# A change to a kernel

A Trainium2 kernel in raw Bass. Each change is traced through the code before it is run; then its result is given, and at the end why.

## The inputs

From the reference program:

~~~python
D_MODEL = 1024
BATCH = 1
SEQ = 256
DEPTH = 2
N_MEM = 256
EPS = 1e-6
A_WIDTH = 512
CONV_WIDTH = 3
POOL_WINDOWS = (2, 4, 8, 16)
POOL_GROUP = 128
B_WIDTH = 512
C_HEADS = 8
C_LATENT = 128
C_HEAD_DIM = 64
IDX_HEADS = 8
IDX_DIM = 64
DSA_TOPK_MAX = 256
Q_BLOCK = 128
REL_BUCKETS = 32
REL_MAX_DIST = 128
D_HEADS = 4
D_KEY = 128
D_VAL = 128
CHUNK = 64
X_HEADS = 4
X_HEAD_DIM = 256
N_KEYS = 128
N_EXPERTS = 16384
PEER_HEADS = 8
PEER_QDIM = 256
PEER_HALF = 128
PEER_TOPK = 16
PEER_BLOCK = 128
EVEN_SPLITS = (512, 512, 512, 512)
ODD_SPLITS = (1024, 128, 512, 64, 8, 512, 512, 512, 512)
EVEN_IN = 2048
ODD_IN = 3784
MIX_WIDTH = 1024
BLOCK = 128
MLA_HEADS = 8
MLA_Q_LORA = 256
MLA_KV_LORA = 128
MLA_NOPE = 64
MLA_ROPE = 32
MLA_V = 64
ROPE_BASE = 10000.0
DIL_HEADS = 8
DIL_HEAD_DIM = 64
DIL_PATTERNS = ((128, 1), (512, 4), (2048, 16))
SWA_Q_HEADS = 16
SWA_KV_HEADS = 2
SWA_HEAD_DIM = 64
SWA_WINDOW = 128
D_FF = -(-8 * D_MODEL // (3 * 256)) * 256
N_ODD = DEPTH // 2
def setup_inputs(seed=0):
    out = dict(first_inputs(seed))
    for name, value in second_inputs(seed + 1).items():
        if name != "x":
            out[name + "_2"] = value
    return out
def setup_inputs(seed=0):
    import zlib
    import numpy as np
    out = dict(_drawn_inputs(seed))
    spreads = {}
    factors = {'even_pool_scale': 2.901,
     'odd_kv_norm': 8.0,
     'odd_hg_norm': 6.684,
     'mem_norm': 5.988,
     'xattn_norm': 7.456,
     'peer_norm': 4.487,
     'e_q_norm_2': 7.498,
     'e_kv_norm_2': 4.002,
     'ffn_norm_2': 2.745,
     'o_sinks_2': 3.558}
    for name, (base, spread) in spreads.items():
        noise = np.random.default_rng([zlib.crc32(name.encode()), seed]).standard_normal(out[name].shape)
        drawn = base * np.exp(spread * noise) if base else spread * noise
        out[name] = __import__('jax').numpy.asarray(drawn.astype(out[name].dtype))
    for name, factor in factors.items():
        out[name] = (out[name] * factor).astype(out[name].dtype)
    return out
~~~

## The kernel

This version passes the check below. Parts that the changes do not touch are left out, as marked.

~~~python
from contextlib import ExitStack
import concourse.bass as bass
from concourse import mybir
import numpy as np
P = 128
T = 256
NT = T // P
D = 1024
DC = D // P
EPS = 1e-6
BLK = 1024
SLOTS = 2
NBUF = 4
BANKS = 4
ALL_BANKS = 8
FAR = -3.0e38
GONE = -3.3e38
NEG = -1.0e30
N_KEYS = 128
KTOP = 16
PH = 8
DSA_TOPK = 64
D_FF = 2816
FC = D_FF // P
LEVELS = (1, 2, 4, 8, 16, 32, 64, 128)
# ... lines 26 to 28 left out
ALU = mybir.AluOpType
ACT = mybir.ActivationFunctionType
AX = mybir.AxisListType
VECS = [("mix_norm", 16), ("xattn_norm", 16), ("peer_norm", 16), ("mem_norm", 8), ("final_norm", 8),
# ... lines 33 to 39 left out
NVEC = _n
CST = {"ident": 0, "ones": 128, "iota": 256}
NCST = 384
NORMS = [("mix0", DC, "mix_norm", 0), ("mem", DC, "mem_norm", 0), ("x0", DC, "xattn_norm", 0),
# ... lines 44 to 47 left out
NORM_NO = {n[0]: i for i, n in enumerate(NORMS)}
ADDS = {"mix0": "even_out", "x0": "x0o", "peer0": None, "mix1": "odd_out", "x1": "x1o", "peer1": None,
        "mix2": "e_out", "ffn0": "ffn0d", "mix3": "o_out", "ffn1": "ffn1d"}
def attention_items(kind):
    heads = {"x0": 4, "x1": 4, "dsa": 8, "mla": 16, "swa": 16}[kind]
    return [(h, tt) for h in range(heads) for tt in range(NT)]
ATT_LAG_PT, ATT_LAG_O = 2, 5
DEEP = 4
def plan_groups():
    groups, blocks = [], []
    def g(key, reader):
        groups.append((key, reader))
    def lin(name, n, reader, per=1):
        for m in range(n):
            g((name, m), reader)
            for b in range(per):
                blocks.append(((name, m, b), (name, m)))
    def att(kind, reader):
        items = attention_items(kind)
        for i in range(len(items) + ATT_LAG_O):
            if i < len(items):
                g((kind, "S", i), reader)
            if 0 <= i - ATT_LAG_PT < len(items):
                g((kind, "PT", i - ATT_LAG_PT), "act")
            if 0 <= i - ATT_LAG_O < len(items):
                g((kind, "O", i - ATT_LAG_O), "dve")
        for tt in range(NT):
            for half in range(2):
                g((kind, "OT", tt, half), "both")
    def norm(name):
        g(("norm", name), "act")
    def keys_values(l):
        x = f"x{l}"
        lin(x + "k", 8, "act")
        if l == 0:
            norm(x)
        for hh in range(2):
            for tt in range(NT):
                g((x + "v", hh, tt), "act")
            for kp in range(4):
                blocks.append(((x + "v", hh, kp), (x + "v", hh, NT - 1)))
    def cross(l):
        x = f"x{l}"
        if l == 0:
            keys_values(0)
        else:
            norm(x)
        lin(x + "q", 8, "act")
        att(x, "act")
        lin(x + "o", 8, "dve")
# ... lines 98 to 106 left out
                for f in range(2):
                    g((p + "s", tt, b, f), "act")
        if l == 0:
            keys_values(1)
        for tt in range(NT):
            g((p + "slotT", tt), "act")
        for q in range(T // 4):
            g((p + "G", q), "act")
        for n in range(N_KEYS):
            g((p + "U", n), "act")
            blocks.append(((p + "u", n), (p + "U", n)))
            blocks.append(((p + "v", n), ("peer", l, n)))
    norm("mix0")
    for m in range(16):
        g(("even_in", m), "act")
        blocks.append((("even_in", m, 0), ("even_in", m)))
        if m == 7:
            norm("mem")
    blocks.append((("pool",), ("pool", 3)))
    for j in range(4):
        g(("pool", j), "both")
    lin("even_out", 8, "dve")
    cross(0)
    peer(0)
    norm("mix1")
# ... lines 132 to 136 left out
    for tt in range(NT):
# ... lines 138 to 140 left out
    for tt in range(NT):
        g(("iw", tt), "dve")
    g(("ckvT",), "act")
    for tt in range(NT):
# ... lines 145 to 148 left out
        for half in range(2):
# ... lines 150 to 171 left out
    for tt in range(NT):
# ... lines 173 to 184 left out
    for tt in range(NT):
# ... lines 186 to 188 left out
    def ffn(l):
        norm(f"ffn{l}")
        for m in range(FC):
            g((f"ffn{l}gu", m, 0), "act")
            g((f"ffn{l}gu", m, 1), "dve")
            for b in range(2):
                blocks.append(((f"ffn{l}gu", m, b), (f"ffn{l}gu", m, b)))
        lin(f"ffn{l}d", 8, "dve", per=3)
# ... lines 197 to 200 left out
    for tt in range(NT):
# ... lines 202 to 209 left out
def build_stacks(nc, x, mem, vecs, cst, w_stream, iw_w, sinks, rel_bias, c_cnt, c_neg, c_masks, c_bucket,
                 c_rope, c_dil, c_swa, out):
    groups, blocks = plan_groups()
    NO = {key: n for n, (key, _) in enumerate(groups)}
    BNO = {key: n for n, (key, _) in enumerate(blocks)}
    reader = ["dve" if r == "both" else r for _, r in groups]
    both_no = {key: n for n, key in enumerate(key for key, r in groups if r == "both")}
    assert len(NO) == len(groups) and len(BNO) == len(blocks)
    seen, rank = {"act": 0, "dve": 0}, []
    for r in reader:
        seen[r] += 1
        rank.append(seen[r])
    bank_of, before, holder, turn = [], [], {}, 0
    for n, (key, _) in enumerate(groups):
        looped = key[0] in ("peer0G", "peer0U", "peer1G", "peer1U")
        turn = key[1] % BANKS if looped else 0 if groups[n - 1][0][0] in ("peer0U", "peer1U") else turn
        bank_of.append(turn)
        before.append(holder.get(turn))
        holder[turn] = n
        turn = (turn + 1) % ALL_BANKS
    with ExitStack() as ctx:
        def sb(name, shape, dt=F32):
            return ctx.enter_context(nc.sbuf_tensor(name, shape, dt))
        def sem(name):
            return ctx.enter_context(nc.semaphore(name))
        def stage(*wanted):
            with ExitStack() as scope:
                held = [scope.enter_context(nc.sbuf_tensor(name, [P] + list(shape), dt)) for name, shape, dt in wanted]
                return [t[tuple([slice(None)] * (len(w[1]) + 1))] for t, w in zip(held, wanted)]
        AR = 32768 - DC * T
        h = stage(("h_before", [AR], F32), ("h", [DC, T], F32))[1]
        (gates,) = stage(("gates", [N_KEYS, T], F32))
        (h_back,) = stage(("h_back", [DC, T], F32))
        MEM0, ATT0 = AR - 2 * DC * T, AR - 2 * DC * T - 9344
        _, memH, memL = stage(("mem_before", [MEM0], F32), ("memH", [DC, T], F32R), ("memL", [DC, T], F32R))
        _, att_L, att_P, att_PT, att_O, att_OTH, att_OTL = stage(
            ("att_before", [ATT0], F32), ("att_L", [DEEP, 258], F32), ("att_P", [DEEP, 258], F32),
            ("att_PT", [DEEP, 256], F32), ("att_O", [2, 1024], F32), ("att_OTH", [8, 256], F32R),
            ("att_OTL", [8, 256], F32R))
        ev_pv, ev_u, ev_c, ev_b, ev_cu, ev_z, ev_s0, ev_s1, ev_s2, ev_s3, ev_pool, ev_cnt, ycat, poolH, poolL, \
            ycatH, ycatL, mem_raw = stage(
                ("ev_pv", [4, 272], F32), ("ev_u", [4, 256], F32), ("ev_c", [4, 256], F32), ("ev_b", [4, 256], F32),
                ("ev_cu", [4, 258], F32), ("ev_z", [4, 256], F32), ("ev_s0", [4, 272], F32), ("ev_s1", [4, 272], F32),
                ("ev_s2", [4, 272], F32), ("ev_s3", [4, 272], F32), ("ev_pool", [4, 256], F32),
                ("ev_cnt", [4, 256], F32), ("ycat", [4, 256], F32), ("poolH", [4, 256], F32R),
# ... lines 255 to 282 left out
                ("ml_kB", [4, 256], F32), ("ml_vB", [2, 512], F32),
                ("ml_nH", [3, 256], F32R), ("ml_nL", [3, 256], F32R), ("ml_q", [8, 256], F32),
                ("ml_k", [8, 256], F32), ("ml_vA", [2, 512], F32), ("ml_rope", [2, 256], F32),
                ("ml_t", [2, 256], F32), ("ml_neg", [2, 256], F32), ("ml_dil", [16, 256], F32),
                ("ml_nf", [3, 256], F32))
        sw_q, sw_k, sw_v, sw_bias = stage(("sw_q", [8, 256], F32), ("sw_k", [256], F32), ("sw_v", [2, 128], F32),
                                          ("sw_bias", [32, 256], F32))
        ff_s, ff_f, ff_aH, ff_aL = stage(("ff_s", [2, 256], F32), ("ff_f", [2, 256], F32),
                                         ("ff_aH", [FC, 256], F32R), ("ff_aL", [FC, 256], F32R))
        sb("arena", [P, 32768])
        (sq,) = stage(("sq", [DC, T], F32))
        (onehot,) = stage(("onehot", [16, P], F32))
        gact, wf, wgtH, wgtL = stage(("gact", [2, T], F32), ("wf", [2, T], F32), ("wgtH", [2, T], F32R),
                                     ("wgtL", [2, T], F32R))
        sb("shared", [P, DC * T])
        hnH, hnL = sb("hnH", [P, DC, T], F32R), sb("hnL", [P, DC, T], F32R)
        ring = sb("ring", [P, SLOTS, 2 * BLK])
        wH, wL = sb("wH", [P, NBUF, BLK], F32R), sb("wL", [P, NBUF, BLK], F32R)
        root_sb = sb("root", [P, T])
        eps = sb("eps", [P, 1])
        vec = sb("vec", [P, NVEC])
        con = sb("con", [P, NCST])
        iww = sb("iww", [P, DC, 8])
        snk = sb("snk", [P, 16])
        rb = sb("rb", [32, 8])
# ... lines 308 to 310 left out
        psum = [ctx.enter_context(nc.psum_tensor(f"bank{i}", [P, 512], F32)) for i in range(ALL_BANKS)]
        psacc = psum[BANKS:]
        relb_dram = nc.dram_tensor("relb_rows", [P, 8, 512], F32, kind="Internal").ap()
        h_dram = nc.dram_tensor("h_parked", [2, P, DC, T], F32, kind="Internal").ap()
        x1k_dram = nc.dram_tensor("x1k_parked", [P, 8, T], F32, kind="Internal").ap()
        x1v_dram = nc.dram_tensor("x1v_parked", [P, 2, 1024], F32, kind="Internal").ap()
        FULL = slice(None)
        hn, memn, pr_q, wgt = (hnH, hnL), (memH, memL), (pr_qH, pr_qL), (wgtH, wgtL)
        ident, ones, iota = con[:, 0:128], con[:, 128:256], con[:, 256:384]
        def V(name, c):
            return vec[:, VOFF[name] + c:VOFF[name] + c + 1]
        def spread(ap, axis, n):
            u = ap.unsqueeze(axis)
            shape = list(u.shape)
            shape[axis] = n
            return u.broadcast_to(shape)
        group_done = sem("group_done")
        read_by = {"act": sem("read_by_act"), "dve": sem("read_by_dve")}
        bank_high = sem("bank_high")
        slot_in = [sem(f"slot_in{i}") for i in range(SLOTS)]
        w_high, w_low = sem("w_high"), sem("w_low")
        v_done = sem("v_done")
        values, highs = sem("values"), sem("highs")
        sq_done, hn_done, h_ready = sem("sq_done"), sem("hn_done"), sem("h_ready")
        chain_v, chain_a = sem("chain_v"), sem("chain_a")
        x_in, mem_in, con_in, cst_in, cnt_in, odd_in_s, rb_in, ml_in, sw_in = [
            sem(n) for n in ("x_in", "mem_in", "tables_in", "small_weights_in", "cnt_in", "odd_consts_in", "relb_in", "mla_consts_in",
                             "swa_bias_in")]
        h_parked, h_back_in, kv_back_in = [sem(n) for n in ("h_parked", "h_back_in", "x1_kv_back_in")]
        kv_parked = [sem(f"x1_kv_parked{i}") for i in range(2)]
        zero_done, ev_y, pooled = sem("zero_done"), sem("ev_y"), sem("pooled")
        att_logits, att_probs = sem("att_logits"), sem("att_probs")
        tops, exps, picks = sem("tops"), sem("exps"), sem("picks")
        onehots, weighted, wgt_high, wgt_low = [sem(n) for n in ("onehots", "weighted", "wgt_high", "wgt_low")]
        rows_out = sem("relb_rows_out")
        lb_max, lb_exp = sem("lb_max"), sem("lb_exp")
        hg_sig, hg_ln, hg_diff, hg_exp, hg_prod = [sem(n) for n in ("hg_sig", "hg_ln", "hg_diff", "hg_exp", "hg_prod")]
        ho_sq_s, silu_s, hg_y = sem("ho_squares"), sem("hg_silu"), sem("hg_y")
        ckv_sq_s, ckvn_s, rel_used = sem("ckv_sq"), sem("ckvn"), sem("rel_used")
        cq_sq_s, mla_n, mla_qk, ff_low = sem("cq_sq"), sem("mla_normed"), sem("mla_qk"), sem("ff_low")
        eps_set, sink_set = sem("eps_set"), sem("sink_set")
        out_done = sem("out_done")
        def freed_by(b):
            return blocks[b][1]
        def last_read(b):
            key = freed_by(b)
            return NO[(f"peer{key[1]}U", min(key[2] + 1, N_KEYS - 1))] if key[0] == "peer" else NO[key]
        def split_high(eng, b, i=None):
            eng.wait_ge(slot_in[b // 2 % SLOTS], 16 * (b // 4 + 1) if i is None else i * 32 + 16 * (b // 4 + 1))
            if b >= NBUF:
                key = freed_by(b - NBUF if i is None else b - NBUF + 8)
                back = 0 if i is None else i * 4 - 4
                if key[0] == "peer":
                    eng.wait_ge(v_done, back + (key[1] * N_KEYS + key[2] + 1))
                else:
                    eng.wait_ge(group_done, back + (NO[key] + 1))
            eng.activation(wH[:, b % NBUF, :], raw(b), ACT.Copy).then_inc(w_high, 1)
        pools = [range(BNO[(f"peer{l}q", 8, 0)], BNO[(f"peer{l}u", 0)] + NBUF) for l in range(2)]
        def split_low(eng, b, i=None):
            if i is None and any(b in (r.start, r.stop) for r in pools):
                eng.wait_ge(w_low, b)
            eng.wait_ge(w_high, b + 1 if i is None else i * 8 + (b + 1))
            eng.tensor_tensor(wL[:, b % NBUF, :], raw(b), wH[:, b % NBUF, :].bitcast(F32),
                              ALU.subtract).then_inc(w_low, 1)
        def raw(b):
            return ring[:, b // 2 % SLOTS, b % 2 * BLK:(b % 2 + 1) * BLK]
        fed = {}
        def feed(eng, n):
            if id(eng) not in fed:
                return
            nxt, split, own = fed[id(eng)]
            while nxt < len(blocks) and (nxt < NBUF or last_read(nxt - NBUF) < n):
                if own(nxt):
                    split(eng, nxt)
                nxt += 1
            fed[id(eng)][0] = nxt
        def read_of(eng, key):
            n = NO[key]
            feed(eng, n)
            eng.wait_ge(read_by[reader[n]], rank[n])
        def filled(eng, key):
            feed(eng, NO[key])
            eng.wait_ge(group_done, NO[key] + 1)
            return psum[bank_of[NO[key]]]
        att_base, probs_base, _b, _q = {}, {}, 0, 0
# ... lines 396 to 399 left out
        def att_span(kind, tt):
            return T if kind in ("x0", "x1") else (tt + 1) * P
        ATT_SCALE = {"x0": 256 ** -0.5, "x1": 256 ** -0.5, "dsa": 128 ** -0.5, "swa": 64 ** -0.5}
        def att_scale(kind, hd):
            if kind == "mla":
                return 96 ** -0.5 if hd < 8 else 64 ** -0.5
            return ATT_SCALE[kind]
        def att_bias(kind, hd, tt):
            if kind == "dsa":
                return od_relb[:, tt * 8 + hd, :]
            if kind == "mla":
                return ml_neg[:, tt, :] if hd < 8 else ml_dil[:, (hd - 8) * 2 + tt, :]
            return sw_bias[:, hd * 2 + tt, :]
        ATT_V = {"x0": 256, "x1": 256, "dsa": 128, "mla": 64, "swa": 64}
        def probs_done(eng, kind, j):
            if kind in ("x0", "x1"):
                read_of(eng, (kind, "S", j))
            else:
                feed(eng, NO[(kind, "S", j)])
                eng.wait_ge(att_probs, probs_base[kind] + j + 1)
        def added(eng, name, c=DC - 1):
            if name in ("peer0", "peer1"):
                feed(eng, NO[(name + "U", N_KEYS - 1)] + 1)
                eng.wait_ge(h_ready, DC * int(name[4]) + c + 1)
            else:
                read_of(eng, (ADDS[name], c))
        block = ctx.enter_context(nc.Block())
        @block.sync
        def _(sp):
            npairs = len(blocks) // 2
            assert npairs % SLOTS == 0
            sp.dma_start(h, x).then_inc(x_in, 16)
            sp.dma_start(con[:, :], cst).then_inc(con_in, 16)
            sp.dma_start(vec[:, :], vecs).then_inc(con_in, 16)
            for p in range(SLOTS):
                sp.dma_start(ring[:, p, :], w_stream[p]).then_inc(slot_in[p], 16)
# ... lines 436 to 440 left out
            for c in range(0, DC, 2):
                sp.wait_ge(hn_done, DC * NORM_NO["final2"] + c + 2)
                sp.dma_start(out[:, c:c + 2, :], sq[:, c:c + 2, :]).then_inc(out_done, 16)
            sp.wait_ge(out_done, 16 * DC // 2)
        @block.gpsimd
        def _(pool):
# ... lines 447 to 454 left out
            def park(l):
                pool.wait_ge(read_by["dve"], rank[NO[(f"x{l}o", DC - 1)]])
                pool.dma_start(h_dram[l], h).then_inc(h_parked, 16)
                fed[id(pool)] = [pools[l].start, split_low, lambda b: b in pools[l]]
# ... lines 459 to 472 left out
                pool.wait_ge(h_parked, 16 * (l + 1))
                pool.wait_ge(weighted, l * N_KEYS + DC)
                pool.dma_start(h_back, h_dram[l]).then_inc(h_back_in, 16)
            park(0)
            added(pool, "peer0")
# ... lines 478 to 491 left out
            for tt in range(NT):
                src = bass.AP(tensor=relb_dram.tensor, offset=T - 1 - tt * P, ap=[[8 * 512 - 1, P], [512, 8], [1, T]])
                pool.dma_start(od_relb[:, tt * 8:(tt + 1) * 8, :], src).then_inc(rb_in, 16)
            pool.wait_ge(group_done, NO[("dsa", "OT", NT - 1, 1)] + 1)
            for buf in kv_parked:
                pool.wait_ge(buf, 16 * 6)
# ... lines 498 to 507 left out
        def _(pe):
            at = [0]
            stands = [0]
            def bank(key):
                n = NO[key]
                assert n == at[0], (key, n, at[0])
                at[0] += 1
                reused(n)
                return psum[bank_of[n]]
            def reused(n):
                if before[n] is not None:
                    pe.wait_ge(read_by[reader[before[n]]], rank[before[n]])
            def w(key):
                b = BNO[key]
                if b >= stands[0]:
                    stands[0] = b + 1
                    pe.wait_ge(w_low, b + 1)
                return wH[:, b % NBUF, :], wL[:, b % NBUF, :]
            def product(dst, left, right, start, stop):
                (lh, ll), (rh, rl) = left, right
                pe.matmul(dst, lh, rh, start=start, stop=False, skip_group_check=True)
                pe.matmul(dst, lh, rl, start=False, stop=False, skip_group_check=True)
                return pe.matmul(dst, ll, rh, start=False, stop=stop, skip_group_check=True)
            def both(pair, *ix):
                return pair[0][ix], pair[1][ix]
            def norm(name, parts, ready, base):
                ps = bank(name)
                for c, part in enumerate(parts):
                    pe.wait_ge(ready, base + c + 1)
                    last = pe.matmul(ps[:, 0:T], ones, part, start=(c == 0), stop=(c == len(parts) - 1))
                last.then_inc(group_done, 1)
            def rms(name):
                i = NORM_NO[name]
                norm(("norm", name), [sq[:, c, :] for c in range(DC)], sq_done, DC * i)
            def normed(name, c):
                pe.wait_ge(hn_done, DC * NORM_NO[name] + c + 1)
            def lin(name, ms, src, nk=DC, per=1, width=P, rows=T, first=None):
                for m in ms:
                    ps = bank((name, m))
                    for k in range(nk):
                        blk = w((name, m, k // 8))
                        if first is not None and m == ms[0]:
                            first(k)
                        last = product(ps[0:width, 0:T], both(blk, FULL, slice(k % 8 * width, (k % 8 + 1) * width)),
                                       both(src, FULL, k), k == 0, k == nk - 1)
                    last.then_inc(group_done, 1)
            def token_major(keys, wkeys, src, cols=512):
                for tt, key in enumerate(keys):
                    ps = bank(key)
                    for k in range(DC):
                        per = DC // len(wkeys)
                        rhs = both(w(wkeys[k // per]), FULL, slice(k % per * cols, (k % per + 1) * cols))
                        last = product(ps[:, 0:cols], both(src, FULL, k, slice(tt * P, (tt + 1) * P)), rhs,
                                       k == 0, k == DC - 1)
                    last.then_inc(group_done, 1)
# ... lines 563 to 602 left out
            def keys_values(l):
                x = f"x{l}"
                lin(x + "k", range(8), memn)
                if l == 0:
                    rms(x)
                for hh in range(2):
                    token_major([(x + "v", hh, tt) for tt in range(NT)], [(x + "v", hh, kp) for kp in range(4)], memn)
            def cross(l):
                x = f"x{l}"
                if l == 0:
                    normed("mem", DC - 1)
                    keys_values(0)
                else:
                    rms(x)
                lin(x + "q", range(8), hn, first=lambda k: normed(x, k))
                if l:
                    pe.wait_ge(kv_back_in, 32)
                read_of(pe, (x + "q", 7))
                attention(x, lambda hd: [x_q[:, 2 * hd + c, :] for c in range(2)],
                          lambda hd: [x_k[:, 2 * hd + c, :] for c in range(2)],
                          lambda hd, s: x_v[:, s, hd * 256:(hd + 1) * 256])
                read_of(pe, (x, "OT", NT - 1, 1))
                lin(x + "o", range(8), (att_OTH, att_OTL))
            def peer(l):
# ... lines 627 to 650 left out
                def tokens(i):
                    for b in range(BANKS):
# ... lines 653 to 655 left out
                        else:
                            pe.wait_ge(read_by["act"], i * BANKS + (rank[n0] + b - BANKS))
                        pe.wait_ge(onehots, i * BANKS + (l * T // 4 + b + 1))
                        for j in range(4):
                            k = (4 * b + j) % 8
# ... lines 661 to 668 left out
                def first(i, j):
                    n = u0 + j
                    if isinstance(i, int):
                        reused(n)
                    else:
                        pe.wait_ge(read_by["act"], i * 4 + (rank[u0] + j - BANKS))
                    pe.wait_ge(w_low, i * 8 + (b0 + 2 * j + 1))
                    blk = both((wH, wL), FULL, (b0 + 2 * j) % NBUF)
                    for k in range(DC):
                        last = product(psum[bank_of[n]][:, 0:T], both(blk, FULL, slice(k * P, (k + 1) * P)),
                                       both(hn, FULL, k), k == 0, k == DC - 1)
                    last.then_inc(group_done, 1)
                def second(i, j):
                    pe.wait_ge(wgt_low, i * 4 + (l * N_KEYS + j + 1))
                    pe.wait_ge(w_low, i * 8 + (b0 + 2 * j + 2))
                    blk = both((wH, wL), FULL, (b0 + 2 * j + 1) % NBUF)
                    for c in range(DC):
                        last = product(psacc[c // 2][:, (c % 2) * T:(c % 2 + 1) * T],
                                       both(blk, FULL, slice(c * P, (c + 1) * P)), both(wgt, FULL, j % 2),
                                       isinstance(i, int) and (i, j) == (0, 0) and c % 2 == 0, False)
                    last.then_inc(v_done, 1)
                first(0, 0)
                for j in range(1, 4):
                    first(0, j)
                    second(0, j - 1)
                with pe.Fori(1, N_KEYS // 4) as i:
                    for j in range(4):
                        first(i, j)
                        second(i, j - 1)
                second(N_KEYS // 4 - 1, 3)
                at[0] += N_KEYS
                stands[0] = b0 + 2 * N_KEYS
            def ffn(l):
                f = f"ffn{l}"
                rms(f)
                for m in range(FC):
                    for s in range(2):
                        ps = bank((f + "gu", m, s))
                        blk = w((f + "gu", m, s))
                        for k in range(DC):
                            if m == 0 and s == 0:
                                normed(f, k)
                            last = product(ps[:, 0:T], both(blk, FULL, slice(k * P, (k + 1) * P)), both(hn, FULL, k),
                                           k == 0, k == DC - 1)
                        last.then_inc(group_done, 1)
                pe.wait_ge(ff_low, FC * (l + 1))
                lin(f + "d", range(8), (ff_aH, ff_aL), nk=FC)
# ... lines 716 to 720 left out
            for j in range(4):
                ps = bank(("pool", j))
                pe.wait_ge(pooled, j + 1)
                product(ps[:, 0:T], both(w(("pool",)), FULL, slice(j * P, (j + 1) * P)),
                        both((poolH, poolL), FULL, j), True, True).then_inc(group_done, 1)
            read_of(pe, ("pool", 3))
            pe.wait_ge(ev_y, 4)
# ... lines 728 to 835 left out
            def half_rows(buf, c, lo):
                return buf[64 * lo:64 * lo + 64, c, :]
# ... lines 838 to 856 left out
        def _(act):
            links, reads, splits = [0], [0], [0]
            fed[id(act)] = [0, split_high, lambda b: True]
            def link(ins):
                links[0] += 1
                ins.then_inc(chain_a, 1)
                act.wait_ge(chain_a, links[0])
            def take(key):
                assert reader[NO[key]] == "act" and rank[NO[key]] == reads[0] + 1, key
                reads[0] += 1
                return filled(act, key)
            def root(key, n):
                ps = take(key)
                act.activation(root_sb[:, :], ps[:, 0:T], ACT.Sqrt, bias=eps[:, :],
                               scale=1.0 / n).then_inc(read_by["act"], 1)
            def high(dst, src, key=None):
                if key:
                    read_of(act, key)
                else:
                    splits[0] += 1
                    act.wait_ge(values, splits[0])
                act.activation(dst, src, ACT.Copy).then_inc(highs, 1)
            def high_of(key, dst, scale=1.0, src=lambda ps: ps[:, 0:T]):
                ps = filled(act, key)
                act.activation(dst, src(ps), ACT.Copy, scale=scale).then_inc(bank_high, 1)
            def squares(name):
                i = NORM_NO[name]
                src = mem_raw if name == "mem" else h
                for c in range(DC):
                    if name == "mem":
                        act.wait_ge(mem_in, 16)
                    elif name == "mix0":
                        act.wait_ge(x_in, 16)
                    elif name == "mix2":
                        act.wait_ge(hn_done, DC * NORM_NO["final"] + c + 1)
                    else:
                        adds = {"final": "peer1", "final2": "ffn1"}.get(name)
                        order = list(ADDS)
                        added(act, adds or order[order.index(name) - 1], c)
                    if i and c == 0:
                        act.wait_ge(hn_done, DC * i)
                    act.activation(sq[:, c, :], src[:, c, :], ACT.Square).then_inc(sq_done, 1)
                root(("norm", name), D)
                if name not in ("final", "final2"):
                    for c in range(DC):
                        high((memH if name == "mem" else hnH)[:, c, :], sq[:, c, :])
            def copy(key, dst, rows=P, cols=T):
                ps = take(key)
                act.activation(dst, ps[0:rows, 0:cols], ACT.Copy).then_inc(read_by["act"], 1)
            def attention(kind):
                items = attention_items(kind)
                base = att_base[kind]
                for i in range(len(items) + ATT_LAG_O):
                    if i < len(items):
# ... lines 911 to 917 left out
                        if i >= DEEP:
                            act.wait_ge(group_done, NO[(kind, "PT", i - DEEP)] + 1)
                        if i >= 8:
                            read_of(act, (kind, "O", i - 8))
# ... lines 922 to 930 left out
                    if 0 <= j < len(items):
# ... lines 932 to 934 left out
                        if j >= DEEP:
                            act.wait_ge(group_done, NO[(kind, "O", j - DEEP)] + 1)
                        act.activation(att_PT[:, j % DEEP, 0:span], ps[:, 0:span], ACT.Copy).then_inc(read_by["act"], 1)
                for tt in range(NT):
                    for half in range(2):
                        high_of((kind, "OT", tt, half), att_OTH[:, half * 4:half * 4 + 4, tt * P:(tt + 1) * P],
                                src=lambda ps: ps[:, :].rearrange("p (a b) -> p a b", a=4))
            def cross(l):
                x = f"x{l}"
                if l == 0:
                    for m in range(8):
                        copy((x + "k", m), x_k[:, m, :])
                    squares(x)
                    for hh in range(2):
                        for tt in range(NT):
                            copy((x + "v", hh, tt), x_v[:, tt, hh * 512:(hh + 1) * 512], cols=512)
                else:
                    squares(x)
                for m in range(8):
                    copy((x + "q", m), x_q[:, m, :])
                attention(x)
            def peer(l):
# ... lines 957 to 978 left out
                for tt in range(NT):
                    ps = take((p + "slotT", tt))
                    act.activation(slotT[:, :, tt * P:(tt + 1) * P], ps[:, 0:3 * P].rearrange("p (a b) -> p a b", a=3),
                                   ACT.Copy).then_inc(read_by["act"], 1)
                n0 = NO[(p + "G", 0)]
                act.wait_ge(h_parked, 16 * (l + 1))
                for buf in kv_parked:
                    act.wait_ge(buf, 16 * 6)
                with act.Fori(0, T // 16) as i:
                    for b in range(BANKS):
                        act.wait_ge(group_done, i * BANKS + (n0 + b + 1))
                        act.activation(gates[:, :, bass.ds(i * 16 + 4 * b, 4)],
                                       psum[bank_of[n0 + b]][:, :].rearrange("p (t n) -> p n t", t=4),
                                       ACT.Copy).then_inc(read_by["act"], 1)
                reads[0] += T // 4
                u0, b0 = NO[(p + "U", 0)], BNO[(p + "u", 0)]
                feed(act, u0)
                assert fed[id(act)][0] == b0 + 4
                def row(i, j, v, u):
                    at = i * 4
                    act.wait_ge(group_done, at + (u0 + j + 1))
                    if not isinstance(i, int) or at + j >= 2:
                        act.wait_ge(weighted, at + (l * N_KEYS + j - 1))
                    act.activation(gact[:, j % 2, :], psum[bank_of[u0 + j]][:, 0:T],
                                   ACT.Gelu_apprx_tanh).then_inc(read_by["act"], 1)
                    act.wait_ge(weighted, at + (l * N_KEYS + j + 1))
                    if not isinstance(i, int) or at + j >= 2:
                        act.wait_ge(v_done, at + (l * N_KEYS + j - 1))
                    act.activation(wgtH[:, j % 2, :], wf[:, j % 2, :], ACT.Copy).then_inc(wgt_high, 1)
                    for b, wanted in ((b0 + 2 * j + 3, v), (b0 + 2 * j + 4, u)):
                        if wanted and isinstance(i, int):
                            split_high(act, b + 8 * i)
                        elif wanted:
                            split_high(act, b, i)
                for j in range(4):
                    row(0, j, j >= 1, True)
                with act.Fori(1, N_KEYS // 4 - 1) as i:
                    for j in range(4):
                        row(i, j, True, True)
                for j in range(4):
                    row(N_KEYS // 4 - 1, j, j < 3, j < 2)
                reads[0] += N_KEYS
                fed[id(act)][0] = b0 + 2 * N_KEYS
            def ffn(l):
                f = f"ffn{l}"
                squares(f)
                for m in range(FC):
                    ps = take((f + "gu", m, 0))
                    if m >= 2:
                        read_of(act, (f + "gu", m - 2, 1))
                    act.activation(ff_s[:, m % 2, :], ps[:, 0:T], ACT.Silu).then_inc(read_by["act"], 1)
                    if m:
                        high(ff_aH[:, m - 1, :], ff_f[:, (m - 1) % 2, :], (f + "gu", m - 1, 1))
                high(ff_aH[:, FC - 1, :], ff_f[:, (FC - 1) % 2, :], (f + "gu", FC - 1, 1))
            act.wait_ge(eps_set, 1)
            squares("mix0")
# ... lines 1035 to 1074 left out
            ps = take(("relb",))
            act.activation(od_rows[0:8, :], ps[0:8, :], ACT.Copy).then_inc(read_by["act"], 1)
            act.wait_ge(hg_prod, 1)
            act.activation(hg_f, hg_f, ACT.Ln).then_inc(hg_ln, 1)
# ... lines 1079 to 1132 left out
        def _(dve):
            links, reads, splits = [0], [0], [0]
            fed[id(dve)] = [0, split_low, lambda b: not any(b in r for r in pools)]
            def link(ins):
                links[0] += 1
                ins.then_inc(chain_v, 1)
                dve.wait_ge(chain_v, links[0])
            def take(key):
                assert reader[NO[key]] == "dve" and rank[NO[key]] == reads[0] + 1, key
                reads[0] += 1
                return filled(dve, key)
            def root(key):
                read_of(dve, key)
                link(dve.reciprocal(root_sb[:, :], root_sb[:, :]))
            def low(dst, src, part):
                splits[0] += 1
                dve.wait_ge(highs, splits[0])
                return dve.tensor_tensor(dst, src, part.bitcast(F32), ALU.subtract)
            def low_of(key, dst, part, src=lambda ps: ps[:, 0:T]):
                ps = take(key)
                dve.wait_ge(bank_high, both_no[key] + 1)
                dve.tensor_tensor(dst, src(ps), part.bitcast(F32), ALU.subtract).then_inc(read_by["dve"], 1)
            def rms(name):
                _, _, gain, col = NORMS[NORM_NO[name]]
                src = mem_raw if name == "mem" else h
                dst = h if name == "final" else sq
                H, L = (memH, memL) if name == "mem" else hn
                whole = name in ("final", "final2")
                root(("norm", name))
                for c in range(DC + 1):
                    if c < DC:
                        dve.scalar_tensor_tensor(dst[:, c, :], src[:, c, :], V(gain, col + c), root_sb[:, :],
                                                 ALU.mult, ALU.mult).then_inc(hn_done if whole else values, 1)
                    if c and not whole:
                        low(L[:, c - 1, :], sq[:, c - 1, :], H[:, c - 1, :]).then_inc(hn_done, 1)
            def add(name):
                for m in range(DC):
                    ps = take((ADDS[name], m))
                    dve.tensor_tensor(h[:, m, :], h[:, m, :], ps[:, 0:T], ALU.add).then_inc(read_by["dve"], 1)
            def attention(kind):
# ... lines 1173 to 1175 left out
                for i in range(len(items) + ATT_LAG_O):
                    if i < len(items):
# ... lines 1178 to 1189 left out
                        else:
                            ps = take((kind, "S", i))
                            L = att_L[:, i % DEEP, :]
                            dve.scalar_tensor_tensor(L[:, 0:span], ps[:, 0:span], scale,
                                                     att_bias(kind, hd, tt)[:, 0:span], ALU.mult,
                                                     ALU.add).then_inc(read_by["dve"], 1)
                            ext = span
                            if kind == "swa":
# ... lines 1198 to 1218 left out
            def peer(l):
# ... lines 1220 to 1281 left out
                def rows(i):
                    for b in range(4):
                        if not isinstance(i, int) or b >= 2:
                            dve.wait_ge(group_done, i * 4 + (n0 + b - 1))
                        for j in range(4):
                            k = (4 * b + j) % 8
                            tok = i * 16 + (4 * b + j)
                            dve.tensor_scalar(onehot[:, k, :], iota, slotT[:, 2, bass.ds(tok, 1)], None, ALU.is_equal)
                            last = dve.tensor_scalar(onehot[:, 8 + k, :], iota, slotT[:, 1, bass.ds(tok, 1)],
                                                     slotT[:, 0, bass.ds(tok, 1)], ALU.is_equal, ALU.mult)
                        last.then_inc(onehots, 1)
# ... lines 1293 to 1298 left out
                def row(i, j, v, u):
                    dve.wait_ge(read_by["act"], i * 4 + (rank[u0] + j))
                    row_no = i * 4 + j
                    dve.tensor_tensor(wf[:, j % 2, :].unsqueeze(1), gact[:, j % 2, :].unsqueeze(1),
                                      gates[:, bass.ds(row_no, 1), :], ALU.mult).then_inc(weighted, 1)
                    dve.wait_ge(wgt_high, i * 4 + (l * N_KEYS + j + 1))
                    dve.tensor_tensor(wgtL[:, j % 2, :], wf[:, j % 2, :], wgtH[:, j % 2, :].bitcast(F32),
                                      ALU.subtract).then_inc(wgt_low, 1)
                    for b, wanted in ((b0 + 2 * j + 3, v), (b0 + 2 * j + 4, u)):
                        if wanted and isinstance(i, int):
                            split_low(dve, b + 8 * i)
                        elif wanted:
                            split_low(dve, b, i)
                dve.wait_ge(w_low, b0 + NBUF)
                for j in range(4):
                    row(0, j, j >= 1, True)
                with dve.Fori(1, N_KEYS // 4 - 1) as i:
                    for j in range(4):
                        row(i, j, True, True)
                for j in range(4):
                    row(N_KEYS // 4 - 1, j, j < 3, j < 2)
                fed[id(dve)][0] = b0 + 2 * N_KEYS
                dve.wait_ge(v_done, (l + 1) * N_KEYS)
                dve.wait_ge(h_back_in, 16 * (l + 1))
                for c in range(DC):
                    dve.tensor_tensor(h[:, c, :], h_back[:, c, :], psacc[c // 2][:, (c % 2) * T:(c % 2 + 1) * T],
                                      ALU.add).then_inc(h_ready, 1)
            def cross(l):
                x = f"x{l}"
                rms(x)
                attention(x)
                add(x)
            def ffn(l):
                f = f"ffn{l}"
                rms(f)
                for m in range(FC):
                    read_of(dve, (f + "gu", m, 0))
                    ps = take((f + "gu", m, 1))
                    if m >= 2:
                        dve.wait_ge(ff_low, l * FC + m - 1)
                    dve.tensor_tensor(ff_f[:, m % 2, :], ff_s[:, m % 2, :], ps[:, 0:T],
                                      ALU.mult).then_inc(read_by["dve"], 1)
                    if m:
                        low(ff_aL[:, m - 1, :], ff_f[:, (m - 1) % 2, :], ff_aH[:, m - 1, :]).then_inc(ff_low, 1)
                low(ff_aL[:, FC - 1, :], ff_f[:, (FC - 1) % 2, :], ff_aH[:, FC - 1, :]).then_inc(ff_low, 1)
                add(f)
# ... lines 1345 to 1406 left out
            dve.tensor_scalar(hg_k, hg_f.rearrange("p (a b) -> p a b", a=4), -1.0, 1.0, ALU.mult,
                              ALU.add).then_inc(hg_prod, 1)
            for tt in range(NT):
                for hd in range(8):
# ... lines 1411 to 1415 left out
                    else:
                        dve.scalar_tensor_tensor(od_sc[:, tt, :], od_rel[:, i % 2, :], od_iw[:, tt, hd:hd + 1],
                                                 od_sc[:, tt, :], ALU.mult, ALU.add).then_inc(rel_used, 1)
                    dve.wait_ge(rel_used, i + 1)
            link(dve.tensor_tensor(od_sc, od_sc, od_neg, ALU.add))
# ... lines 1421 to 1426 left out
            def keep_level(li, lv):
                mask = spread(hg_mask[:, li, :].bitcast(U32), 1, 4)
                for half in range(2):
                    ps = take(("level", lv, half))
                    dve.copy_predicated(hg_S[:, half * 4:half * 4 + 4, :], mask,
                                        ps[:, :].rearrange("p (a b) -> p a b", a=4)).then_inc(read_by["dve"], 1)
            def eight_more():
                for tt in range(NT):
                    last = dve.max(small[:, 64 + 8 * tt:72 + 8 * tt], od_sc[:, tt, :])
                link(last)
                for tt in range(NT):
                    last = dve.match_replace(od_sc[:, tt, :], small[:, 64 + 8 * tt:72 + 8 * tt], od_sc[:, tt, :], GONE)
                link(last)
# ... lines 1440 to 1443 left out
                    def halves(buf, odd):
                        return buf.rearrange("p (n o s) -> p n o s", o=2, s=s)[:, :, odd, :]
# ... lines 1446 to 1465 left out
            QX = hg_QL[0][:, 0:512].rearrange("p (h s) -> p h s", s=P)
            KX = hg_KL[0][:, 0:512].rearrange("p (h s) -> p h s", s=P)
# ... lines 1468 to 1560 left out
    def cut(wt, cols, width=P):
        part = wt[:, cols]
        return part.reshape(-1, P, part.shape[1]).transpose(1, 0, 2).reshape(P, -1)
    def chunk(wt, m):
        return cut(wt, slice(m * P, (m + 1) * P))
# ... lines 1566 to 1578 left out
    groups, blocks = plan_groups()
    out = np.zeros((len(blocks), P, BLK), np.float32)
    for n, (key, _) in enumerate(blocks):
# ... lines 1582 to 1656 left out
def kernel(**inputs):
# ... lines 1658 to 1660 left out
    def columns(v):
        return np.ascontiguousarray(v).reshape(-1, P).T
    def feature_major(v):
        return np.ascontiguousarray(v.reshape(T, DC, P).transpose(2, 1, 0))
# ... lines 1665 to 1674 left out
    for name, v in arrays.items():
        v = np.ascontiguousarray(v)
        sent["in_" + name] = v
        aps[name] = nc.dram_tensor("in_" + name, v.shape, mybir.dt.from_np(v.dtype), kind="ExternalInput").ap()
    aps["out"] = nc.dram_tensor("out_0", (P, DC, T), F32, kind="ExternalOutput").ap()
# ... lines 1680 to 1684 left out
~~~

## The check

Each version is built for the chip and then run in the instruction-level simulator with its race detector on. The run must end, and the outputs must be finite and agree with the reference within bounds. A version can fail by a data race, a semaphore race, a deadlock, NaN or inf, wrong values, a read of memory that it has not written, or a refusal by the build. The simulator fills memory that was never written with NaN and refuses most reads of bytes that still belong to an earlier tile.

## Change 1, to the kernel above

~~~diff
--- before.py
+++ after.py
@@ -116,6 +116,8 @@
             g((p + "U", n), "act")
             blocks.append(((p + "u", n), (p + "U", n)))
             blocks.append(((p + "v", n), ("peer", l, n)))
+        for c in range(DC):
+            g((p + "turned", c), "dve")
     norm("mix0")
     for m in range(16):
         g(("even_in", m), "act")
@@ -222,7 +224,8 @@
     bank_of, before, holder, turn = [], [], {}, 0
     for n, (key, _) in enumerate(groups):
         looped = key[0] in ("peer0G", "peer0U", "peer1G", "peer1U")
-        turn = key[1] % BANKS if looped else 0 if groups[n - 1][0][0] in ("peer0U", "peer1U") else turn
+        looped = looped or key[0] in ("peer0turned", "peer1turned")
+        turn = key[1] % BANKS if looped else 0 if groups[n - 1][0][0] in ("peer0turned", "peer1turned") else turn
         bank_of.append(turn)
         before.append(holder.get(turn))
         holder[turn] = n
@@ -292,6 +295,7 @@
         sb("arena", [P, 32768])
         (sq,) = stage(("sq", [DC, T], F32))
         (onehot,) = stage(("onehot", [16, P], F32))
+        (sums,) = stage(("sums", [NT, D], F32))
         gact, wf, wgtH, wgtL = stage(("gact", [2, T], F32), ("wf", [2, T], F32), ("wgtH", [2, T], F32R),
                                      ("wgtL", [2, T], F32R))
         sb("shared", [P, DC * T])
@@ -331,7 +335,7 @@
         w_high, w_low = sem("w_high"), sem("w_low")
         v_done = sem("v_done")
         values, highs = sem("values"), sem("highs")
-        sq_done, hn_done, h_ready = sem("sq_done"), sem("hn_done"), sem("h_ready")
+        sq_done, hn_done = sem("sq_done"), sem("hn_done")
         chain_v, chain_a = sem("chain_v"), sem("chain_a")
         x_in, mem_in, con_in, cst_in, cnt_in, odd_in_s, rb_in, ml_in, sw_in = [
             sem(n) for n in ("x_in", "mem_in", "tables_in", "small_weights_in", "cnt_in", "odd_consts_in", "relb_in", "mla_consts_in",
@@ -341,6 +345,7 @@
         zero_done, ev_y, pooled = sem("zero_done"), sem("ev_y"), sem("pooled")
         att_logits, att_probs = sem("att_logits"), sem("att_probs")
         tops, exps, picks = sem("tops"), sem("exps"), sem("picks")
+        sums_out = sem("sums_out")
         onehots, weighted, wgt_high, wgt_low = [sem(n) for n in ("onehots", "weighted", "wgt_high", "wgt_low")]
         rows_out = sem("relb_rows_out")
         lb_max, lb_exp = sem("lb_max"), sem("lb_exp")
@@ -419,8 +424,7 @@
                 eng.wait_ge(att_probs, probs_base[kind] + j + 1)
         def added(eng, name, c=DC - 1):
             if name in ("peer0", "peer1"):
-                feed(eng, NO[(name + "U", N_KEYS - 1)] + 1)
-                eng.wait_ge(h_ready, DC * int(name[4]) + c + 1)
+                read_of(eng, (name + "turned", c))
             else:
                 read_of(eng, (ADDS[name], c))
         block = ctx.enter_context(nc.Block())
@@ -682,10 +686,12 @@
                     pe.wait_ge(wgt_low, i * 4 + (l * N_KEYS + j + 1))
                     pe.wait_ge(w_low, i * 8 + (b0 + 2 * j + 2))
                     blk = both((wH, wL), FULL, (b0 + 2 * j + 1) % NBUF)
-                    for c in range(DC):
-                        last = product(psacc[c // 2][:, (c % 2) * T:(c % 2 + 1) * T],
-                                       both(blk, FULL, slice(c * P, (c + 1) * P)), both(wgt, FULL, j % 2),
-                                       isinstance(i, int) and (i, j) == (0, 0) and c % 2 == 0, False)
+                    for tt in range(NT):
+                        for half in range(2):
+                            last = product(psacc[2 * tt + half][:, :],
+                                           both(wgt, FULL, j % 2, slice(tt * P, (tt + 1) * P)),
+                                           both(blk, FULL, slice(half * 512, (half + 1) * 512)),
+                                           isinstance(i, int) and (i, j) == (0, 0), False)
                     last.then_inc(v_done, 1)
                 first(0, 0)
                 for j in range(1, 4):
@@ -698,6 +704,14 @@
                 second(N_KEYS // 4 - 1, 3)
                 at[0] += N_KEYS
                 stands[0] = b0 + 2 * N_KEYS
+                for half in range(2):
+                    for tt in range(NT):
+                        pe.wait_ge(sums_out, 4 * l + 2 * half + tt + 1)
+                    for c in range(4 * half, 4 * half + 4):
+                        ps = bank((p + "turned", c))
+                        for tt in range(NT):
+                            last = pe.transpose(ps[:, tt * P:(tt + 1) * P], sums[:, tt, c * P:(c + 1) * P], ident)
+                        last.then_inc(group_done, 1)
             def ffn(l):
                 f = f"ffn{l}"
                 rms(f)
@@ -1019,6 +1033,10 @@
                     row(N_KEYS // 4 - 1, j, j < 3, j < 2)
                 reads[0] += N_KEYS
                 fed[id(act)][0] = b0 + 2 * N_KEYS
+                act.wait_ge(v_done, (l + 1) * N_KEYS)
+                for half in range(2):
+                    act.activation(sums[:, 0, half * 512:(half + 1) * 512], psacc[half][:, :],
+                                   ACT.Copy).then_inc(sums_out, 1)
             def ffn(l):
                 f = f"ffn{l}"
                 squares(f)
@@ -1319,10 +1337,12 @@
                     row(N_KEYS // 4 - 1, j, j < 3, j < 2)
                 fed[id(dve)][0] = b0 + 2 * N_KEYS
                 dve.wait_ge(v_done, (l + 1) * N_KEYS)
+                for half in range(2):
+                    dve.tensor_copy(sums[:, 1, half * 512:(half + 1) * 512], psacc[2 + half][:, :]).then_inc(sums_out, 1)
                 dve.wait_ge(h_back_in, 16 * (l + 1))
                 for c in range(DC):
-                    dve.tensor_tensor(h[:, c, :], h_back[:, c, :], psacc[c // 2][:, (c % 2) * T:(c % 2 + 1) * T],
-                                      ALU.add).then_inc(h_ready, 1)
+                    ps = take((p + "turned", c))
+                    dve.tensor_tensor(h[:, c, :], h_back[:, c, :], ps[:, 0:T], ALU.add).then_inc(read_by["dve"], 1)
             def cross(l):
                 x = f"x{l}"
                 rms(x)
~~~

### Trace

1. Hunks in order.
   - plan_groups: 8 new groups `(p + "turned", c)` per layer, reader dve, after the U groups.
   - Bank plan: turned c gets bank c % 4; the group after them restarts at bank 0.
   - New overlay `sums` [P, 2, 1024] F32, staged between `arena` and `shared`.
   - `h_ready` goes; `sums_out` comes; `added` for peer0/peer1 now waits `read_by["dve"]` at turned c.
   - PE `second`: operands swapped, so psacc[2*tt+half] holds tokens by features.
   - PE tail: waits on `sums_out`, then 16 transposes into 8 groups.
   - act tail: waits `v_done`, copies psacc[0] and psacc[1] to sums[:,0], two increments of `sums_out`.
   - dve tail: copies psacc[2] and psacc[3] to sums[:,1], two increments of `sums_out`, then adds from the turned banks.

2. Does the swapped accumulation have legal shapes? `both(wgt, FULL, j % 2, slice(tt * P, (tt + 1) * P))` is [128 keys, 128 tokens] stationary. `blk` cut to 512 columns is the moving operand. The output is [128, 512] fp32, one full bank. The start flag is set only at (0, 0), once for each of four banks, and each first product covers the whole bank. The Trainium skill (PSUM) says the first matmul's flag clears the bank's bits and later ones accumulate, which is what happens here. Value: sum over keys of wgt[key, token] times v[key, feature]. That closes.

3. Are the banks safe? U124..U127 hold banks 0..3, so turned 0..3 wait through `reused` for act's reads of those, and turned 4..7 wait for dve's reads of turned 0..3. The psacc banks are 4..7, disjoint. act reads banks 4 and 5 while dve reads 6 and 7, so no two engines share a bank. Later users of banks 4..7 come on PE after the half-1 waits, which need all four copies (4l+4). That orders them.

4. Space and overlay: each `stage` frees its tensors on return, and `sb("shared", [P, DC * T])` then takes the same bytes. `sums` is 2*1024 floats, 8192 bytes, exactly the 2048 floats of `shared`. So nothing grows. Its map: sums[0, 0:512] lies over gact, sums[0, 512:1024] over wf, sums[1, 0:512] over wgtH, sums[1, 512:1024] over wgtL, and all of it over sq.

5. Can the copies overwrite live gact/wf/wgt? act waits `v_done` (l+1)*128. The last `second` is behind wgt_low of the last row, which dve raises after reading wf and wgtH; gact was read earlier, behind `weighted`. dve overwrites wgtH and wgtL after the same v_done, so PE's reads have ended. No hazard on entry.

6. Counting `sums_out` for l = 0. act does two increments: half 0, then half 1, of tt = 0. dve does two: half 0, then half 1, of tt = 1. Each engine starts when `v_done` reaches 128; no line makes either wait for the other. PE waits with `4 * l + 2 * half + tt + 1`: values 1 and 2 for half 0, then 3 and 4 for half 1.
   Can value 2 be reached without dve's half 0? act alone gives it: sums[0, 0:512] then sums[0, 512:1024], count 2, with dve still on its first copy. PE then transposes `sums[:, 1, 0:128]`, which may still hold wgtH bytes. Equally, dve alone gives 2 while act's half 0 is unwritten. Even value 1 can be met by act's or dve's first increment.
   The expression assumes the interleaving act, dve, act, dve, and no wait enforces it. The printed code elsewhere keeps one increasing engine per such count, and where `w_low` changes hands it has `eng.wait_ge(w_low, b)` at the pool boundaries. Nothing like that stands here. The waits at 1 and 2 are thus open to different increments on every run, and the read after them is unordered with one copy. Value 4 is sound, since it needs all four.

7. Layer 1: base 4, waits 5..8. Layer 0's four increments precede it because PE's wait at 4 leads to turned 4..7 and everything after. The fault repeats inside layer 1 only, with no cross-layer leak.

8. Exit from the overlay: after peer0 comes `squares("mix1")`, with `added(act, "peer0", c)` and then a write of `sq[:, c, :]`. sq c covers floats 256c..256c+255. For c = 1 that is sums[0, 256:512], read by turned 2 and 3, while act has waited only for dve's read of turned 1. For c = 2 it is sums[0, 512:768], read by turned 4 and 5, with only turned 2 waited for. PE's transposes of turned 4 wait for turned 0's read and then run beside act, so nothing orders act's write behind them. Does the earlier `hn_done` wait at c == 0 help? It refers to norms before this one, so no. A second fault follows: a data race between act's sq writes and PE's sums reads, later in time than step 6.

9. Deadlock check: act's `read_of` calls `feed` before its wait, so it splits the next blocks once v_done is 128, already met. dve's `take` feeds split_low on `w_high`, which act supplies after its two copies. PE needs sums_out 4, which comes from both engines before any take. The count of dve reads stays right: turned groups are ranked and taken in order c = 0..7. No cycle.

10. Operand legality: `pe.transpose` fp32 from SBUF to PSUM [128, 128] with ident fp32 gives feature-by-token in columns tt*128, matching h_back[:, c, :]. dve's add has one PSUM input. act and dve write SBUF. All legal. Uses of the removed `h_ready` in left-out lines are unseen, and the verdict does not rest on them.

11. Weighing: the build side and arithmetic look sound. Two ordering faults exist. The one met first is `sums_out`, raised by act and dve with no order between them and waited at 1 and 2 by PE; it holds on every schedule as an ambiguous wait, and the read of an unready sums half comes right behind it. The sq-over-sums write comes later. The forecast is a semaphore race on `sums_out`, with a data race on sums as the nearest alternative.

Verdict before the run: it fails with a semaphore race (chance of passing: 3 in 100).

### Result

The version failed with a semaphore race.

~~~text
SemaphoreRace: PE (I-3114) waits for semaphore $137 sums_out >= 1, which can be met by DVE (I-16245) (incremented it to 1) and also by Activation (I-12389) (incremented it to 3), Activation (I-12390) (incremented it to 4): on hardware the wait may pass after either.
~~~

## Trying a fix

Step 6 found this: PE (I-3114) waits for `sums_out` >= 1, which DVE (I-16245) meets, or Activation (I-12389, I-12390), there counted 3 and 4. Each producer needs its own semaphore. Step 8's overlay race needs act to wait until all transposes have read `sums`.

~~~diff
--- before.py
+++ after.py
@@ -346,5 +346,5 @@
         att_logits, att_probs = sem("att_logits"), sem("att_probs")
         tops, exps, picks = sem("tops"), sem("exps"), sem("picks")
-        sums_out = sem("sums_out")
+        sums_out = {"act": sem("sums_by_act"), "dve": sem("sums_by_dve")}
         onehots, weighted, wgt_high, wgt_low = [sem(n) for n in ("onehots", "weighted", "wgt_high", "wgt_low")]
         rows_out = sem("relb_rows_out")
@@ -706,6 +706,6 @@
                 stands[0] = b0 + 2 * N_KEYS
                 for half in range(2):
-                    for tt in range(NT):
-                        pe.wait_ge(sums_out, 4 * l + 2 * half + tt + 1)
+                    for side in ("act", "dve"):
+                        pe.wait_ge(sums_out[side], 2 * l + half + 1)
                     for c in range(4 * half, 4 * half + 4):
                         ps = bank((p + "turned", c))
@@ -1037,5 +1037,6 @@
                 for half in range(2):
                     act.activation(sums[:, 0, half * 512:(half + 1) * 512], psacc[half][:, :],
-                                   ACT.Copy).then_inc(sums_out, 1)
+                                   ACT.Copy).then_inc(sums_out["act"], 1)
+                filled(act, (p + "turned", DC - 1))
             def ffn(l):
                 f = f"ffn{l}"
@@ -1339,5 +1340,6 @@
                 dve.wait_ge(v_done, (l + 1) * N_KEYS)
                 for half in range(2):
-                    dve.tensor_copy(sums[:, 1, half * 512:(half + 1) * 512], psacc[2 + half][:, :]).then_inc(sums_out, 1)
+                    dve.tensor_copy(sums[:, 1, half * 512:(half + 1) * 512],
+                                    psacc[2 + half][:, :]).then_inc(sums_out["dve"], 1)
                 dve.wait_ge(h_back_in, 16 * (l + 1))
                 for c in range(DC):
~~~

Each semaphore now has one producer, counting to 2 per layer, so half 0 waits for both first copies. `filled` feeds the splits before act waits for turned 7, so dve's low splits can still finish and no cycle appears. The squares then write `sq` behind every read of `sums`. One more semaphore is used. A pass is likely; the main risk is a fault in left-out lines. Chance of passing: 87 in 100.

The patched version passed the check.

The run confirms the patched version on the check, though not on a chip. It cures both races; the `filled` line was not run alone. It gives up act's first `sq` writes beside the later transposes, and keeps the staging by halves. "Each producer needs its own semaphore" is too strong: one wait on `sums_out` for `4 * l + 4` would also do, at the cost of that staging.

## Why change 1 failed

The deciding rule is the one for a wait for at least a count: where every increment adds 1, as here, an increment that the wait did not count is safe only when it is ordered after the wait, or after the increments that it counted. Here neither held between the two engines. Before the change DVE alone raised `h_ready`, and it added straight from `psacc`.

Bytes that PE still reads may be overwritten only behind its completion. Before the change PE's last reads in this overlay ended by `v_done`, which DVE awaited before raising `h_ready`.

A chip could be harmed too. The engines run unsynchronised except through semaphores, as the Trainium skill's architecture page says, so PE could transpose bytes not yet copied. No run on a chip is shown.

The trace in hindsight. The forecast was right. Step 6 decided it, with the counts 1 and 2 open to either engine.

Step 8's second fault is real by the code, but no run reported it. It already applies at c = 0, where floats 0 to 255 hold the columns of turned 0 and 1 while act has waited for turned 0 only. The patched version leaves `sums` over `sq` and makes act wait for turned 7 before its squares.

Steps 2, 3 and 9 find no fault in the swapped product, the banks and the progress of the engines. The patched version keeps the product and the bank plan, and it passed the check.

To carry over. When two engines fill parts of a buffer and raise one shared count, check whether each waited value can be reached only by the intended copies. Where every increment adds 1, a smaller value is safe only where each increment that it does not count is ordered after the wait, or after the increments that it counts.
